# A change to a kernel

A Trainium2 kernel in raw Bass. Each change is traced through the code before it is run; then its result is given, and at the end why.

## The inputs

From the reference program:

~~~python
D_MODEL = 1024
BATCH = 1
SEQ = 256
DEPTH = 1
PLE_DIM = 256
EPS = 1e-6
RET_HEADS = 4
RET_DK = 128
RET_DV = 128
RET_CHUNK = 128
SWA_HEADS = 8
SWA_KV_HEADS = 2
SWA_GROUP = SWA_HEADS // SWA_KV_HEADS
SWA_HD = 64
WINDOW = 128
N_GROUPS = 4
EXPERTS_PER_GROUP = 8
N_EXPERTS = N_GROUPS * EXPERTS_PER_GROUP
EXPERT_FF = 256
TOP_K = 2
RET_QK = RET_HEADS * RET_DK
RET_V = RET_HEADS * RET_DV
SWA_Q = SWA_HEADS * SWA_HD
SWA_KV = SWA_KV_HEADS * SWA_HD
IN_SPLITS = (RET_QK, RET_QK, RET_V, RET_V, SWA_Q, SWA_KV, SWA_KV, D_MODEL, D_MODEL)
IN_WIDTH = sum(IN_SPLITS)
DEPTH_2 = 2
CTX_LEN = 256
GRID_W = 64
N_BRANCHES = 3
NA_HEADS = 8
NA_HEAD_DIM = 64
NA_WIDTH = NA_HEADS * NA_HEAD_DIM
NA_WIN_H = 8
NA_WIN_W = 16
GM_GROUPS = 4
GM_CHUNK = 128
GM_GROUP_DIM = 128
GM_WIDTH = GM_GROUPS * GM_GROUP_DIM
MLA_HEADS = 8
MLA_Q_RANK = 256
MLA_KV_RANK = 128
MLA_NOPE = 64
MLA_ROPE = 32
MLA_V = 64
MLA_QK = MLA_NOPE + MLA_ROPE
ROPE_AXIS_PAIRS = MLA_ROPE // 4
ROPE_THETA = 10000.0
def setup_inputs(seed=0):
    out = dict(first_inputs(seed))
    for name, value in second_inputs(seed + 1).items():
        if name != "x":
            out[name + "_2"] = value
    return out
def setup_inputs(seed=0):
    import zlib
    import numpy as np
    out = dict(_drawn_inputs(seed))
    spreads = {}
    factors = {'ret_gn_g': 3.67,
     'q_norm_g': 4.237,
     'k_norm_g': 4.325,
     'b_router_group': 3.081,
     'b_router_expert': 2.678,
     'ple_gate_norm_g': 8.0,
     'ple_norm_g': 6.32,
     'ctx_2': 3.168,
     'g_norm1_2': 8.0,
     'g_norm2_2': 5.313,
     'na_q_gain_2': 8.0,
     'na_k_gain_2': 8.0,
     'na_rpb_2': 43.308,
     'gm_ln_g_2': 8.0,
     'gm_ln_b_2': 8.0,
     'gm_b_s_2': 8.0,
     'mla_cq_gain_2': 8.0,
     'mla_ckv_gain_2': 8.0,
     'mla_w_uq_2': 2.936,
     'mla_q_gain_2': 8.0,
     'mla_k_gain_2': 8.0,
     'attn_sinks': 8.0}
    for name, (base, spread) in spreads.items():
        noise = np.random.default_rng([zlib.crc32(name.encode()), seed]).standard_normal(out[name].shape)
        drawn = base * np.exp(spread * noise) if base else spread * noise
        out[name] = jnp.asarray(drawn.astype(out[name].dtype))
    for name, factor in factors.items():
        out[name] = (out[name] * factor).astype(out[name].dtype)
    return out
~~~

## The kernel

This version passes the check below. Parts that the changes do not touch are left out, as marked.

~~~python
from contextlib import ExitStack
import numpy as np
import concourse.bass as bass
from concourse import mybir
F32 = mybir.dt.float32
F32R = mybir.dt.float32r
ALU = mybir.AluOpType
ACT = mybir.ActivationFunctionType
AX = mybir.AxisListType
P = 128
D = 1024
KD = D // P
S = 256
ST = S // P
EPS = 1e-6
NEG = -1e30
RET_H, RET_D = 4, 128
SWA_H, SWA_D, SWA_KV = 8, 64, 2
N_GROUPS, PER_GROUP, FF = 4, 8, 256
N_EXP = N_GROUPS * PER_GROUP
FT = FF // P
NA_H, NA_D = 8, 64
GRID_W, WIN_W = 64, 16
GM_G = 4
MLA_H, MLA_QK, MLA_NOPE, MLA_ROPE, MLA_V = 8, 96, 64, 32, 64
# ... lines 26 to 39 left out
N_VEC = _n
LC_G, LC_B, LC_WS, LC_BS, N_LC = 0, 512, 1024, 1536, 2048
RING = 3
SLOT = 2048
# ... lines 44 to 51 left out
N_STAT = 6
# ... lines 53 to 70 left out
        self.tiles = []
        self.tile_at = {}
        self.freed = {}
# ... lines 74 to 87 left out
        self.freed[name] = (reader, self.read[reader])
# ... lines 89 to 158 left out
    first, n = {"q": (0, 4), "cq": (4, 2), "u": (6, 4 if l == 0 else 2)}[name]
# ... lines 160 to 164 left out
    at = lambda name, n=512: w[:, C1[name]:C1[name] + n]
# ... lines 166 to 197 left out
        at = lambda name, n=512: w[:, C2[name]:C2[name] + n]
# ... lines 199 to 237 left out
def program(nc, t, out):
    plan = make_plan(t)
    ctx = ExitStack()
    with ctx:
        def sb(name, shape, dtype=F32):
            return ctx.enter_context(nc.sbuf_tensor(name, shape, dtype))
# ... lines 244 to 248 left out
        def sem(name):
            return ctx.enter_context(nc.semaphore(name))
        X = sb("X", [P, KD, 2 * S])
        HHF, HH = views("HHF", [P, 2 * SLOT], "HH", [P, KD, 2 * S])
        HLF, HL = views("HLF", [P, 2 * SLOT], "HL", [P, KD, 2 * S])
        ring = sb("ring", [P, RING, SLOT])
        A, AR = views("A", [P, 16384], "AR", [P, 16384])
        BR = sb("BR", [P, 4096])
        SQ = sb("SQ", [P, 2, 512])
        SCR, CR = views("SCR", [P, BUFS * 2 * CHUNK], "CR", [P, BUFS, 2, CHUNK])
        R = sb("R", [P, 2, 512])
        TMP = sb("TMP", [P, 2, 512])
        CST = sb("CST", [P, 3, P])
        VEC = sb("VEC", [P, N_VEC])
        LC = sb("LC", [P, N_LC])
        ROPE = sb("ROPE", [P, 2 * S + 2 * MLA_QK])
        MOD = sb("MOD", [P, 2, 48, 2])
        MA = sb("MA", [P, 2, 2, KD])
        SM = sb("SM", [P, 320])
        JUNK = sb("JUNK", [P, D])
        IDS = sb("IDS", [P, GROUPS_O], mybir.dt.int32)
        PS = ctx.enter_context(nc.psum_tensor("PS", [P, 8, 512], F32))
        IDENT, ONES, BLK = CST[:, 0, :], CST[:, 1, :], CST[:, 2, :]
# ... lines 272 to 277 left out
        NM, SUM, RIN, MX, ESINK = (SM[:, 8 * i:8 * i + N_STAT] for i in range(5))
# ... lines 279 to 285 left out
        NS2 = cut(0, KD, 512)
        RQ, RK, RV, RG = cut(0, 4, S), cut(1024, 4, S), cut(2048, ST, 512), cut(3072, 4, S)
        QK, SV, YR, YS = cut(4096, 6, S), cut(5632, ST, P), cut(5888, 4, S), cut(6912, 4, S)
# ... lines 289 to 293 left out
        HTH = AR[:, 4096:6144].rearrange("p (t n) -> p t n", t=ST)
        HTL = AR[:, 6144:8192].rearrange("p (t n) -> p t n", t=ST)
        YHI, YLO = AR[:, 8192:9216], AR[:, 9216:10240]
        GAT = AR[:, 10240:11264].rearrange("p (g t n) -> p g t n", g=2, t=ST)
        SCA = AR[:, 11264:11776].rearrange("p (b n) -> p b n", b=2)
        TW = cut(11776, 2, S)
        HID, HIDT = cut(12288, 2, S), cut(12800, 2, S)
# ... lines 301 to 307 stand in the diff
        BASE, FAR, NTH, STEPS = (BR[:, K1:K1 + 32], BR[:, K1 + 32:K1 + 64], BR[:, K1 + 64:K1 + 64 + GROUPS_O],
                                 BR[:, K1 + 64 + GROUPS_O:K1 + 64 + GROUPS_O + ENOUGH])
        IOTA = BR[:, 2 * D:2 * D + ROUNDS * P].rearrange("p (g n) -> p g n", g=ROUNDS // 2)
        RT = R[:, :, :].rearrange("p a n -> p (a n)")
        PICK = RT[:, 0:128].rearrange("p (i t e) -> p i t e", i=2, t=ST)
        BOTH = RT[:, 128:192].rearrange("p (t e) -> p t e", t=ST)
        POS, PLACE = (RT[:, at:at + 64].rearrange("p (t e) -> p t e", t=ST) for at in (192, 256))
# ... lines 315 to 320 stand in the diff
        COUNT = RT[:, 1008:1008 + GROUPS_O]
        MW = LC[:, :].rearrange("p (b n) -> p b n", b=2)
# ... lines 323 to 332 left out
        tile_ready = sem("tile_ready")
        freed = {"act": sem("tile_freed_by_act"), "dve": sem("tile_freed_by_dve")}
        phase = {e: sem(f"phase_{e}") for e in ("pe", "act", "dve")}
        act_step, dve_step = sem("act_step"), sem("dve_step")
        squares, rstd, scaled, normed = sem("squares"), sem("rstd"), sem("scaled"), sem("normed")
# ... lines 338 to 348 left out
        over_landed = [sem(f"overflow_chunk_landed{i}") for i in range(OW)]
        more_landed = [sem(f"more_overflow_landed{i}") for i in range(NW)]
# ... lines 351 to 360 stand in the diff
        y_ready, y_hi, y_lo = sem("y_ready"), sem("y_high"), sem("y_split")
        scatter_ready, scattered = sem("scatter_ready"), sem("scattered")
# ... lines 363 to 368 left out
        c_again, silu_again, mod_used, mod_step = (sem("c_loaded_again"), sem("silu_c_again"), sem("w_mod_used"),
                                                   sem("mod_step"))
# ... lines 371 to 373 left out
        router_group, router_exp, router_top = sem("router_group"), sem("router_exp"), sem("router_top")
# ... lines 375 to 413 left out
        def lane_weights(n):
            W = expert_slot(n)
# ... lines 416 to 476 left out
        def norm_items(l):
# ... lines 478 to 481 left out
            items = [([b["NK"][:, i, :]], [SQ[:, i % 2, :]], BLK, 1.0 / NA_D, [f"nak_{l}"]) for i in range(4)]
# ... lines 483 to 491 left out
        def _(sp):
            for dst, src in ((X[:, :, 0:S], t["xT"].rearrange("(k p) n -> p k n", p=P)),
                             (VEC[:, :], t["vec"]), (CST[:, :, :], t["cst"])):
                sp.dma_start(dst, src).then_inc(loaded_x, 16)
            def wait_used(n):
                kind, count = plan.block_end[plan.blocks[n][0]]
                sp.wait_ge(tile_ready if kind == "tile" else lo_done, count)
            def load_block(n, fresh=False):
# ... lines 500 to 502 left out
                sp.dma_start(ring[:, n % RING, 0:kt * cols].rearrange("p (k n) -> p k n", k=kt),
# ... lines 504 to 506 left out
            for dst, src in ((BR[:, 0:t["mask1"].shape[1]], t["mask1"]), (SM[0:1, 256:256 + 36], t["b_r"]),
                             (A[:, 14336:14336 + 2 * D], t["c_rows"]),
                             (X[:, :, S:2 * S], t["ctxT"].rearrange("(k p) n -> p k n", p=P)),
                             (ROPE[:, :], t["rope"]), (PIN, t["pT"].rearrange("(k p) n -> p k n", p=P))):
                sp.dma_start(dst, src).then_inc(loaded_in, 16)
# ... lines 512 to 514 left out
            def load_expert_chunk(n):
                r, c = divmod(n, EXP_CHUNKS)
                if n < 2:
                    for m in range(n, n + 2):
# ... lines 519 to 524 stand in the diff
                sp.dma_start(expert_slot(n)[:, 0:len(e), :], t["w_exp"][e[0]:e[-1] + 1, c].rearrange("e p n -> p e n")
                             ).then_inc(moe_landed[n % NW], 16)
            for n in range(EXPERT_CHUNKS):
                load_expert_chunk(n)
            n0 = plan.n_before_moe
            for n in range(n0, plan.block_at["w_B0gv0"]):
                if n < n0 + RING:
                    wait_expert_used(sp, EXPERT_CHUNKS - NW + min(n % RING, 1))
                load_block(n, fresh=n < n0 + RING)
            sp.wait_ge(x_ready, 2 * KD)
            sp.dma_start(BR[:, :], t["na_bias"][0]).then_inc(bias_loaded, 16)
            for n in range(plan.block_at["w_B0gv0"], len(plan.blocks)):
                load_block(n)
            for k in range(0, KD, 2):
                sp.wait_ge(x_ready, X_UPDATES - KD + k + 2)
                sp.dma_start(out[k * P:k * P + 2 * P].rearrange("(k p) n -> p k n", p=P), X[:, k:k + 2, 0:S]
                             ).then_inc(stored, 16)
            sp.wait_ge(stored, 16 * KD // 2)
# ... lines 543 to 584 left out
        def _(pe):
# ... lines 586 to 588 left out
            waits = []
# ... lines 590 to 594 left out
            def open_tile(name):
                n = plan.tile_at[name]
                if n >= ACC:
                    reader, count = plan.freed[plan.tiles[n - ACC][0]]
                    pe.wait_ge(freed[reader], count)
                return PS[:, n % ACC, :]
# ... lines 601 to 610 left out
            def split_weights():
                i = c["chunk"]
                c["chunk"] += 1
                pe.wait_ge(lo_done, i + 1)
                return chunk_views(i)[1:]
            def product(bank, w, x, k, start, stop):
                (wh, wl), (xh, xl) = w, x
                pe.matmul(bank, wh, xh, start=start, stop=False)
                pe.matmul(bank, wh, xl, start=False, stop=False)
                return pe.matmul(bank, wl, xh, start=False, stop=stop)
            def fm3(tile, T, x=None):
                bank = open_tile(tile)
                W = split_weights()
# ... lines 624 to 629 left out
            def fm3_first(tiles, T):
                banks = [open_tile(tile) for tile in tiles]
                W = [split_weights() for _ in tiles]
# ... lines 633 to 653 left out
            def tm3_small(name, n, cols, bias=None):
                W = split_weights()
                for j in range(n):
                    at = slice(j * P, j * P + P)
                    bank = open_tile(f"{name}{j}")
                    for k in range(KD):
                        if waits:
                            pe.wait_ge(normed, waits.pop(0))
                        mm = product(bank[:, 0:cols], (HH[:, k, at], HL[:, k, at]), [w[:, k, :] for w in W], k,
                                     k == 0, k == KD - 1 and bias is None)
                    if bias is not None:
                        mm = pe.matmul(bank[:, 0:cols], ONES[0:1, :], bias, start=False, stop=True)
                    mm.then_inc(tile_ready, 1)
# ... lines 667 to 741 left out
            def merge(L, n, T):
                for b in range(n):
                    yh, yl = branch_parts(b, T)
                    for hf in range(2):
                        for j in range(4):
                            fm3(f"{L}gate{b}{hf}{j}", T)
                        for j in range(4):
                            bank = open_tile(f"{L}o{b}{hf}{j}")
                            if j % 2 == 0:
                                W = split_weights()
# ... lines 752 to 786 left out
            def ret_scores(hd):
                bank = open_tile(f"ret_s{hd}")
                pe.matmul(bank[:, 0:S], RK[:, hd, 0:P], RQ[:, hd, :], start=True, stop=True)
                pe.matmul(bank[:, S:S + P], RK[:, hd, P:S], RQ[:, hd, P:S], start=True, stop=True
                          ).then_inc(tile_ready, 1)
            ret_scores(0)
            for hd in range(RET_H):
# ... lines 794 to 798 left out
                pe.matmul(bank[:, P:S], RV[:, 1, hd * P:hd * P + P], RSM[:, hd % 2, S:S + P], start=False, stop=True
                          ).then_inc(tile_ready, 1)
            pe.wait_ge(evac, 1)
            yr = YR.rearrange("p h n -> p (h n)")
            for j in range(2):
                pe.matmul(open_tile(f"ret_mean{j}"), ONES, yr[:, j * 512:j * 512 + 512], start=True, stop=True
                          ).then_inc(tile_ready, 1)
            for j in range(2):
                bank = open_tile(f"ret_var{j}")
                pe.wait_ge(varsq, j + 1)
                pe.matmul(bank, ONES, SQ[:, j, :], start=True, stop=True).then_inc(tile_ready, 1)
            next_phase()
            attention(swa_units())
            next_phase()
            merge("A", 2, S)
# ... lines 814 to 837 stand in the diff
            def gather(g, dp):
                if dp == 0:
# ... lines 840 to 847 stand in the diff
                    for j in range(ST):
                        for part in (HTH, HTL):
                            mm = pe.matmul(bank[:, i * S:i * S + S], part[:, j, d * P:d * P + P], GAT[:, g % 2, j, :],
# ... lines 851 to 860 stand in the diff
                    for kk in range(2):
                        k = 2 * q + kk
                        for h in range(LANES):
                            at = (b % 2) * P + h * LANE
                            mm = pe.matmul(GU[h * LANE:h * LANE + LANE, :], XS[:, (b // 2) % 2, k, at:at + LANE],
# ... lines 866 to 871 stand in the diff
                    mm = pe.transpose(GU[:, f * P:f * P + P], HID[:, b % 2, f * P:f * P + P], IDENT)
                mm.then_inc(hid_turned, 1)
# ... lines 874 to 879 stand in the diff
                    n = EXP_CHUNKS * b + 4 + f
                    if half == 0:
                        wait_landed(pe, n)
                    W = lane_weights(n)
                    if half and f == FT - 1:
                        mm.then_inc(moe_used, 1)
                    for h in range(LANES):
                        mm = pe.matmul(YB[half][h * LANE:h * LANE + LANE, :],
                                       HIDT[:, b % 2, f * P + h * LANE:f * P + h * LANE + LANE],
                                       W[h][:, half * 512:half * 512 + 512], start=(f == 0), stop=(f == FT - 1),
# ... lines 890 to 899 left out
            for dp in range(4):
                gather(0, dp)
            for b in range(ROUNDS):
                nxt = b // 2 + 1
# ... lines 904 to 909 stand in the diff
                down(b, 0)
                if 2 * nxt < ROUNDS:
# ... lines 912 to 914 left out
            W = weights("ple")
            for j in range(8):
                fm(W, f"ple{j}", j * P, P, lambda k: PIN[:, k, :], 2, S)
# ... lines 918 to 926 left out
            for l in range(2):
# ... lines 928 to 931 left out
                items = norm_items(l)
# ... lines 933 to 1025 left out
        def _(act):
# ... lines 1027 to 1033 left out
            def step(ins):
                c["step"] += 1
                ins.then_inc(act_step, 1)
                act.wait_ge(act_step, c["step"])
# ... lines 1038 to 1048 left out
            def bank(name):
                split(name)
                act.wait_ge(tile_ready, plan.tile_at[name] + 1)
                return bank_of(name)
# ... lines 1053 to 1083 left out
            def attention(units):
# ... lines 1085 to 1088 left out
                def expo(u):
# ... lines 1090 to 1096 left out
                    act.activation(PROB[:, g % N_P, 0:x["nk"]], score_bank(g)[:, 0:x["nk"]], ACT.Exp, bias=nm,
                                   accum_out=SUM[:, g % N_STAT:g % N_STAT + 1]).then_inc(exp_done, 1)
# ... lines 1099 to 1173 left out
            for hd in range(RET_H):
                act.activation(YR[:, hd, :], bank(f"ret_y{hd}")[:, 0:S], ACT.Copy).then_inc(freed["act"], 1)
# ... lines 1176 to 1184 left out
            next_phase()
            act.dma_start(IOTA.rearrange("p g n -> p (g n)"), t["iota"]).then_inc(iota_loaded, 16)
            merge("A", [YR, YS], BR[:, 0:KD * S].rearrange("p (k n) -> p k n", k=KD), S)
# ... lines 1188 to 1205 stand in the diff
            def copy_slots(g, dp):
                act.wait_ge(gathered, 4 * g + dp + 1)
                act.activation(XS[:, g % 2, 2 * dp:2 * dp + 2, :].rearrange("p d n -> p (d n)"), gathered_bank(g, dp),
                               ACT.Copy).then_inc(slots_copied, 1)
            def y_high(b, half):
                act.wait_ge(y_ready, 2 * b + half + 1)
                act.activation(YHI[:, half * 512:half * 512 + 512], YB[half], ACT.Copy).then_inc(y_hi, 1)
            for dp in range(4):
                copy_slots(0, dp)
            for b in range(ROUNDS):
# ... lines 1216 to 1221 stand in the diff
                    copy_slots(nxt, 2 * (b % 2))
                y_high(b, 0)
                if 2 * nxt < ROUNDS:
# ... lines 1225 to 1229 left out
            norm("n_pleg", KD, lambda k: X[:, k, 0:S], lambda k: NS[:, k, 0:S], S, 1.0 / D, lambda k: "ple7")
            norm_high(S)
            act.wait_ge(freed["act"], plan.freed["ple7"][1])
# ... lines 1233 to 1245 left out
            for l in range(2):
# ... lines 1247 to 1251 left out
                items, h0 = norm_items(l), c["hn"]
# ... lines 1253 to 1341 left out
        def _(dve):
# ... lines 1343 to 1350 left out
            def step(ins):
                c["step"] += 1
                ins.then_inc(dve_step, 1)
                dve.wait_ge(dve_step, c["step"])
# ... lines 1355 to 1360 left out
            def bank(name):
                split(name)
                dve.wait_ge(tile_ready, plan.tile_at[name] + 1)
                return bank_of(name)
            def own(name):
                dve.wait_ge(freed["dve"], plan.freed[name][1])
# ... lines 1367 to 1369 left out
            def add_square(k, T, where):
                dve.wait_ge(squares, c["squares"] + k + 1)
                ins = dve.tensor_tensor(where[:, 0, 0:T], where[:, 0, 0:T], where[:, k, 0:T], ALU.add)
# ... lines 1373 to 1383 left out
            def norm_split(T, gain, shift=None, where=NS):
# ... lines 1385 to 1390 left out
                def rest(st, k):
# ... lines 1392 to 1394 left out
                    if shift is None:
                        ins = dve.tensor_tensor(HL[:, k, at], where[:, k, at], HH[:, k, at], ALU.subtract)
                    else:
                        ins = dve.scalar_tensor_tensor(out=HL[:, k, at], in0=where[:, k, at], scalar=shift(st, k),
# ... lines 1399 to 1443 left out
            def merge(L, ys, Y, T):
# ... lines 1445 to 1450 left out
                for b in range(n):
# ... lines 1452 to 1458 left out
                    for hf in range(2):
                        for j in range(4):
# ... lines 1461 to 1463 left out
                            dve.wait_ge(freed["act"], plan.freed[gate][1])
                            ps, y = bank(name)[:, 0:T], Y[:, hf * 4 + j, 0:T]
                            dst = y if b == 0 else TMP[:, j % 2, 0:T]
                            dve.tensor_tensor(dst, SG[:, j, 0:T], ps, ALU.mult).then_inc(freed["dve"], 1)
                            own(name)
                            if b:
                                ins = dve.tensor_tensor(y, y, TMP[:, j % 2, 0:T], ALU.add)
                                if b == n - 1:
                                    c["merged"] += 1
                                    ins.then_inc(merged, 1)
# ... lines 1474 to 1476 left out
                                else:
                                    step(ins)
                            if L == "A":
# ... lines 1480 to 1531 stand in the diff
                a, b = SUMS
                step(dve.tensor_tensor(PAST, n.rearrange("p (o e) -> p o e", o=1).broadcast_to([P, ENOUGH, N_EXP]),
                                       STEPS.rearrange("p (j o) -> p j o", o=1).broadcast_to([P, ENOUGH, N_EXP]),
                                       ALU.is_gt))
                step(dve.tensor_reduce(MORE, PAST.rearrange("p j e -> p e j"), AX.X, ALU.add))
                step(dve.tensor_tensor(a[:, pad + 1:pad + 32], MORE[:, 1:32], MORE[:, 0:31], ALU.add))
                step(dve.tensor_copy(a[:, pad:pad + 1], MORE[:, 0:1]))
                for d in (2, 4, 8, 16):
# ... lines 1540 to 1545 stand in the diff
                def twice(x):
                    return x.rearrange("p (o e) -> p o e", o=1).broadcast_to([P, ST, N_EXP])
                step(dve.scalar_tensor_tensor(out=POS, in0=rank, scalar=LANE - 0.5, in1=twice(GAP), op0=ALU.is_gt,
# ... lines 1549 to 1563 stand in the diff
                step(dve.tensor_tensor(BELOW, ends, nth, ALU.is_le))
                step(dve.tensor_reduce(COUNT, BELOW, AX.X, ALU.add))
                dve.tensor_scalar(IDS[:, :], COUNT, float(EXP_CHUNKS * P), LOCAL, ALU.mult, ALU.add).then_inc(ids_ready, 1)
            def gather_matrix(g):
# ... lines 1568 to 1571 left out
                for j in range(ST):
                    step(dve.tensor_scalar(TG, IOTA[:, g, :], VALS[:, 0, j:j + 1], None, ALU.is_equal))
                    ins = dve.scalar_tensor_tensor(out=GAT[:, g % 2, j, :], in0=IOTA[:, g, :], scalar=VALS[:, 1, j:j + 1],
                                                   in1=TG, op0=ALU.is_equal, op1=ALU.add)
                    if j < ST - 1:
                        step(ins)
                ins.then_inc(gather_ready, 1)
            def scatter_matrix(b):
# ... lines 1580 to 1590 left out
                dve.scalar_tensor_tensor(out=SCA[:, b % 2, :], in0=ROWS[:, 1, :], scalar=at, in1=TW[:, 1, :],
                                         op0=ALU.is_equal, op1=ALU.add).then_inc(scatter_ready, 1)
            steps = [[(n, st) for n in range(MOD_TILES) for st in range(2 if l == 0 or n < 2 * KD else 1)]
                     for l in range(2)]
            def modulate_next(l):
# ... lines 1596 to 1606 left out
                dve.tensor_tensor_reduce(out=JUNK[:, :], in0=(MW, MW2)[l][:, n % 2, :], in1=(SC, SC2)[l][:, st, :], scale=1.0,
                                         scalar=0.0, op0=ALU.mult, op1=ALU.add,
                                         accum_out=MOD[:, l, n, st:st + 1]).then_inc(mod_step, 1)
# ... lines 1610 to 1654 left out
            for j in range(2):
                name = f"ret_mean{j}"
                at = slice(j * 512, j * 512 + 512)
                dve.scalar_tensor_tensor(out=yr[:, at], in0=bank(name), scalar=-1.0 / RET_D, in1=yr[:, at],
                                         op0=ALU.mult, op1=ALU.add).then_inc(freed["dve"], 1)
# ... lines 1660 to 1666 left out
            for hd in range(RET_H):
                r = R[:, hd // 2, (hd % 2) * S:(hd % 2) * S + S]
                step(dve.scalar_tensor_tensor(out=YR[:, hd, :], in0=YR[:, hd, :], scalar=vec("ret_g", hd), in1=r,
                                              op0=ALU.mult, op1=ALU.mult))
                dve.scalar_tensor_tensor(out=YR[:, hd, :], in0=YR[:, hd, :], scalar=vec("ret_b", hd),
                                         in1=RG[:, hd, :], op0=ALU.add, op1=ALU.mult).then_inc(ret_done, 1)
            YA = BR[:, 0:KD * S].rearrange("p (k n) -> p k n", k=KD)
            merge("A", [YR, YS], YA, S)
            for j in range(KD):
                name = f"Aout{j}"
                dve.tensor_tensor(X[:, j, 0:S], X[:, j, 0:S], bank(name)[:, 0:S], ALU.add).then_inc(freed["dve"], 1)
                own(name)
# ... lines 1679 to 1681 left out
                    modulate_next(0)
            dve.memset(TMP[:, 1, :], 0.0)
            split("n_ffn")
# ... lines 1685 to 1707 stand in the diff
                dve.tensor_tensor(YLO[:, at], YB[half], YHI[:, at], ALU.subtract).then_inc(y_lo, 1)
            for b in range(ROUNDS):
                dve.wait_ge(silu_done, b + 1)
                dve.scalar_tensor_tensor(out=HID[:, b % 2, :], in0=HID[:, b % 2, :], scalar=WSLOT[:, b % 2:b % 2 + 1],
                                         in1=GU[:, S:2 * S], op0=ALU.mult, op1=ALU.mult).then_inc(hid_done, 1)
# ... lines 1713 to 1719 left out
            for d in range(KD):
                dve.tensor_tensor(X[:, d, 0:S], X[:, d, 0:S], acc(d), ALU.add).then_inc(x_ready, 1)
# ... lines 1722 to 1727 left out
            dve.wait_ge(normed, c["normed"])
            for j in range(KD):
                split(f"pleg{j}")
                dve.wait_ge(freed["act"], plan.freed[f"pleg{j}"][1])
                dve.tensor_tensor(TMP[:, j % 2, 0:S], SG[:, j % 4, 0:S], PL[:, j, :], ALU.mult).then_inc(gate_used, 1)
                dve.wait_ge(gate_used, j + 1)
                dve.tensor_tensor(X[:, j, 0:S], X[:, j, 0:S], TMP[:, j % 2, 0:S], ALU.add).then_inc(x_ready, 1)
# ... lines 1735 to 1750 left out
            for l in range(2):
                L, b = f"B{l}", lens(l)
                T = b["T"]
                def residual(name, j, tile, last=True):
                    for s in range(T // S):
                        at = slice(s * S, s * S + S)
                        ins = dve.scalar_tensor_tensor(out=X[:, j, at], in0=bank(name)[:, at],
# ... lines 1758 to 1768 left out
                items = norm_items(l)
                mv = SM[:, 40:40 + 2 * (T // P)].rearrange("p (t s) -> p t s", s=2)
                def project(name, n=4):
                    behind = norms_behind(l, name) if name in ("q", "cq", "u") else {}
                    for j in range(n):
# ... lines 1774 to 1777 left out
                        for tile, _ in behind.get(j, []):
# ... lines 1779 to 1781 left out
                            for x, (gain, k) in zip(items[i][0], items[i][4]):
                                w = x.shape[-1]
                                ins = dve.scalar_tensor_tensor(out=x, in0=x, scalar=vec(gain, k),
# ... lines 1785 to 1792 left out
                for q_ in range(T // P):
# ... lines 1794 to 1799 left out
                    ins = dve.bn_aggr(mv[:, q_, :], SM[:, 192:198])
# ... lines 1801 to 1927 left out
    lg = np.log1p(-np.exp2(-5.0 - np.arange(RET_H)))
# ... lines 1929 to 1951 left out
        for half in range(2):
# ... lines 1953 to 2022 left out
~~~

## The check

Each version is built for the chip and then run in the instruction-level simulator with its race detector on. The run must end, and the outputs must be finite and agree with the reference within bounds. A version can fail by a data race, a semaphore race, a deadlock, NaN or inf, wrong values, a read of memory that it has not written, or a refusal by the build. The simulator fills memory that was never written with NaN and refuses most reads of bytes that still belong to an earlier tile. The race detector takes semaphore waits and drains, with what follows from them, as order. Queue order serves between TensorE's matmuls and transposes, except in the row-tile case below; on another engine it does not order a compute instruction's write after an earlier compute instruction's read, whatever the distance. It also counts as data races, when nothing orders them, two engines on one PSUM bank and 32-partition quadrant, reads included; two matmuls from different row tiles of one tiling mode into one bank and quadrant; and two Pool instructions in which different Q7 cores both read or both write the same 16 partitions, the cores being counted from each operand's start partition. A wait on an engine's compute instruction covers its earlier compute instructions. Most reads of SBUF or PSUM bytes last written under another tensor's name are refused, padding included.

## Change 1, to the kernel above

~~~diff
--- before.py
+++ after.py
@@ -301,7 +301,6 @@
         TG = A[:, 13312:13568]
         SC = cut(14336, 2, D)
         ROWS = SQ[:, :, :].rearrange("p a (b n) -> p (a b) n", b=2)
-        DIAG = JUNK[:, :].rearrange("p (v n) -> p v n", v=8)
         K0 = RET_H * 384 + SWA_H * 2 * P
         UPPER, SLOTS, LOCAL = BR[:, K0:K0 + P], BR[:, K0 + P:K0 + P + ROUNDS], BR[:, K0 + P + ROUNDS:K0 + P + ROUNDS + 1]
         K1 = K0 + P + ROUNDS + 1
@@ -315,6 +314,13 @@
         CHOSEN = RT[:, 320:448].rearrange("p (i t e) -> p i t e", i=2, t=ST)
         SUMS = [RT[:, 448:496], RT[:, 496:544]]
         MORE, GAP = RT[:, 544:576], RT[:, 576:608]
+        RX, at = {}, 0
+        for name, n in (("logits", 36 * ST), ("equal", 8 * ST), ("best", ST), ("gmax", ST), ("m1", ST), ("m2", ST),
+                        ("dist", ST), ("ratio", ST), ("gw", ST), ("s", ST), ("group", N_GROUPS * ST),
+                        ("gsub", N_GROUPS * ST), ("gexp", N_GROUPS * ST), ("e8", 8 * ST), ("rest", 8 * ST),
+                        ("first", 8 * ST), ("second", 8 * ST), ("in_group", 32 * ST)):
+            RX[name] = TMP[:, 1, at:at + n]
+            at += n
         PAST = RT[:, 608:608 + 32 * ENOUGH].rearrange("p (j e) -> p j e", j=ENOUGH)
         VALS, WSLOT = SM[:, 296:304].rearrange("p (v t) -> p v t", v=4), SM[:, 304:306]
         BELOW = RT[:, 496:496 + 32 * GROUPS_O].rearrange("p (j e) -> p j e", j=GROUPS_O)
@@ -351,10 +357,9 @@
         iota_loaded = sem("iota_loaded")
         moe_landed = [sem(f"expert_chunk_landed{i}") for i in range(NW)]
         moe_used = sem("expert_chunk_used")
-        masks_ready, ranks_ready, diag_ready, rows_ready, rows_copied, ids_ready = (
-            sem("masks_ready"), sem("ranks_ready"), sem("diag_ready"), sem("rows_ready"), sem("rows_copied"),
-            sem("overflow_ids_ready"))
-        h_turned, h_hi, h_lo = sem("h_turned"), sem("h_turned_high"), sem("h_turned_split")
+        masks_ready, ranks_ready, rows_ready, rows_copied, ids_ready = (
+            sem("masks_ready"), sem("ranks_ready"), sem("rows_ready"), sem("rows_copied"), sem("overflow_ids_ready"))
+        h_turned, h_copied = sem("h_turned"), sem("h_copied")
         gather_ready, gathered, slots_copied = sem("gather_ready"), sem("gathered"), sem("slots_copied")
         silu_done, hid_done, hid_turned, hid_copied = (sem("moe_silu"), sem("moe_hid"), sem("moe_hid_turned"),
                                                        sem("moe_hid_copied"))
@@ -519,6 +524,8 @@
                         wait_used([x for x in range(plan.n_before_moe) if x % RING == m][-1])
                 elif n < NW:
                     sp.wait_ge(tile_ready, after_router)
+                    if n >= 4:
+                        sp.wait_ge(h_turned, 2 * ST * (n - 3))
                 else:
                     wait_expert_used(sp, n - NW)
                 e = experts_of(r)
@@ -814,24 +821,33 @@
             project_out("A", S)
             norm_sums("n_ffn", KD, ns(S, NS2), S)
             h_ready(1)
-            tm3_small("router", ST, 36, SM[0:1, 256:256 + 36])
+            W = split_weights()
+            logits = [open_tile(f"router{j}")[:, 0:36] for j in range(ST)]
             for j in range(ST):
-                for d in range(KD):
-                    mm = pe.transpose(PS[:, 4 + 2 * j + d // 4, (d % 4) * P:(d % 4) * P + P],
-                                      NS2[:, d, j * P:j * P + P], IDENT)
-                    if d % 4 == 3:
-                        mm.then_inc(h_turned, 1)
+                pe.matmul(logits[j], ONES[0:1, :], SM[0:1, 256:256 + 36], start=True, stop=False)
+            for k in range(KD):
+                pe.wait_ge(normed, waits.pop(0))
+                for j in range(ST):
+                    at = slice(j * P, j * P + P)
+                    mm = product(logits[j], (HH[:, k, at], HL[:, k, at]), [w[:, k, :] for w in W], k, False, k == KD - 1)
+                    if k == KD - 1:
+                        mm.then_inc(tile_ready, 1)
+            for i in range(4 * ST):
+                if i >= 2 * ST:
+                    pe.wait_ge(h_copied, i - 2 * ST + 1)
+                j, half = i // 2 % ST, i % 2
+                for d in range(4 * half, 4 * half + 4):
+                    at = d * 2 * S + j * P
+                    mm = pe.transpose(PS[:, 4 + i % 4, (d % 4) * P:(d % 4) * P + P],
+                                      (HHF if i < 2 * ST else HLF)[:, at:at + P], IDENT)
+                mm.then_inc(h_turned, 1)
             pe.wait_ge(masks_ready, 1)
             pe.matmul(GU[:, 0:32], UPPER, BOTH[:, 0, :], start=True, stop=True)
             pe.matmul(GU[:, 32:64], UPPER, BOTH[:, 1, :], start=True, stop=False)
             pe.matmul(GU[:, 32:64], ONES, BOTH[:, 0, :], start=False, stop=True)
             pe.matmul(GU[:, 64:96], ONES, BOTH[:, 0, :], start=True, stop=False)
             pe.matmul(GU[:, 64:96], ONES, BOTH[:, 1, :], start=False, stop=True).then_inc(ranks_ready, 1)
-            pe.wait_ge(diag_ready, 1)
-            for v in range(2):
-                pe.matmul(PS[:, 1 + v, :], ONES, JUNK[:, v * 512:v * 512 + 512], start=True, stop=True
-                          ).then_inc(rows_ready, 1)
-            pe.wait_ge(h_lo, 4)
+            pe.wait_ge(h_copied, 4 * ST)
             for b in range(4):
                 pe.matmul(PS[:, 4 + b, :], TMP[:, 0, 0:P], TMP[:, 0, :], start=True, stop=False,
                           skip_group_check=True)
@@ -840,8 +856,8 @@
                     pe.wait_ge(gather_ready, g + 1)
                 if g:
                     pe.wait_ge(slots_copied, 4 * g + dp)
-                elif dp == 2:
-                    pe.wait_ge(rows_copied, 2)
+                if g == 1 and dp == 0:
+                    pe.wait_ge(rows_copied, 1)
                 bank = gathered_bank(g, dp)
                 for i in range(2):
                     d = 2 * dp + i
@@ -851,10 +867,10 @@
                                            start=(j == 0 and part is HTH), stop=(j == ST - 1 and part is HTL))
                 mm.then_inc(gathered, 1)
             def gate_up(b):
-                pe.wait_ge(slots_copied, 4 * (b // 2) + 4)
                 if b:
                     pe.wait_ge(hid_copied, b)
                 for q in range(4):
+                    pe.wait_ge(slots_copied, 4 * (b // 2) + max(q + 1, 2))
                     n = EXP_CHUNKS * b + q
                     wait_landed(pe, n)
                     W = lane_weights(n)
@@ -866,6 +882,13 @@
                                            W[h][:, kk * 512:kk * 512 + 512], start=(k == 0), stop=(k == KD - 1),
                                            tile_position=(0, h * LANE))
                     mm.then_inc(moe_used, 1)
+            def token_rows():
+                for v in range(2):
+                    for i in range(4):
+                        mm = pe.matmul(PS[:, 1 + v, i * P:i * P + P],
+                                       VALS[:, 2 * v + i // 2, i % 2:i % 2 + 1].broadcast_to([P, P]), IDENT,
+                                       start=True, stop=True)
+                    mm.then_inc(rows_ready, 1)
             def turn_hidden(b):
                 pe.wait_ge(hid_done, b + 1)
                 for f in range(FT):
@@ -874,6 +897,8 @@
             def down(b, half):
                 if half == 0:
                     pe.wait_ge(hid_copied, b + 1)
+                    if b == 0:
+                        pe.wait_ge(rows_copied, 2)
                 if b:
                     pe.wait_ge(y_lo, 2 * b - 1 + half)
                 for f in range(FT):
@@ -904,6 +929,8 @@
                 gate_up(b)
                 if b:
                     scatter(b - 1)
+                else:
+                    token_rows()
                 turn_hidden(b)
                 if 2 * nxt < ROUNDS:
                     gather(nxt, 2 * (b % 2))
@@ -1188,18 +1215,19 @@
             norm("n_ffn", KD, lambda k: X[:, k, 0:S], lambda k: NS2[:, k, 0:S], S, 1.0 / D, lambda k: f"Aout{k}")
             norm_high(S, where=NS2)
             split("router1")
-            for j in range(ST):
-                r = TMP[:, 1, j * S:j * S + S]
-                act.wait_ge(router_group, j + 1)
-                act.activation(r[:, 44:48], r[:, 40:44], ACT.Exp, accum_out=r[:, 48:49]).then_inc(router_exp, 1)
-                act.wait_ge(router_top, j + 1)
-                act.activation(r[:, 107:108], r[:, 106:107], ACT.Exp).then_inc(router_exp, 1)
-                if j == 0:
-                    for i in range(2 * ST):
-                        act.wait_ge(h_turned, i + 1)
-                        act.activation(HTH[:, i // 2, (i % 2) * 512:(i % 2) * 512 + 512], PS[:, 4 + i, :], ACT.Copy
-                                       ).then_inc(h_hi, 1)
-            for v in range(2):
+            def turned(i):
+                act.wait_ge(h_turned, i + 1)
+                act.activation((HTH if i < 2 * ST else HTL)[:, i // 2 % ST, (i % 2) * 512:(i % 2) * 512 + 512],
+                               PS[:, 4 + i % 4, :], ACT.Copy).then_inc(h_copied, 1)
+            turned(0)
+            turned(1)
+            act.wait_ge(router_group, 1)
+            act.activation(RX["gexp"], RX["gsub"], ACT.Exp).then_inc(router_exp, 1)
+            for i in range(2, 4 * ST):
+                turned(i)
+            act.wait_ge(router_top, 1)
+            act.activation(RX["ratio"], RX["dist"], ACT.Exp).then_inc(router_exp, 1)
+            def copy_rows(v):
                 act.wait_ge(rows_ready, v + 1)
                 act.activation(ROWS[:, 2 * v:2 * v + 2, :].rearrange("p v n -> p (v n)"), PS[:, 1 + v, :], ACT.Copy
                                ).then_inc(rows_copied, 1)
@@ -1216,6 +1244,9 @@
                 nxt = b // 2 + 1
                 wait_expert_used(act, EXP_CHUNKS * b + 3)
                 act.activation(HID[:, b % 2, :], GU[:, 0:S], ACT.Silu).then_inc(silu_done, 1)
+                if b == 0:
+                    for v in range(2):
+                        copy_rows(v)
                 act.wait_ge(hid_turned, b + 1)
                 act.activation(HIDT[:, b % 2, :], GU[:, 0:S], ACT.Copy).then_inc(hid_copied, 1)
                 if 2 * nxt < ROUNDS:
@@ -1480,52 +1511,55 @@
                                 modulate_next(0)
                 for j in range(4):
                     merged_rest(4 + j)
-            def columns(j):
-                r = TMP[:, 1, j * S:j * S + S]
-                return r, {n: r[:, i:i + 1] for n, i in dict(gmax=49, gw=50, best=51, m1=104, m2=105, dist=106,
-                                                             ratio=107, s=108).items()}
-            def route(j):
-                r, col = columns(j)
+            def route():
                 at = VEC_AT["priority"][0]
-                pri8, pri4 = VEC[:, at:at + 8], VEC[:, at + 4:at + 8]
-                name = f"router{j}"
-                dve.tensor_copy(r[:, 0:36], bank(name)[:, 0:36]).then_inc(freed["dve"], 1)
-                own(name)
-                def first_of_max(out, v, m, pri, tmp):
+                def per_tile(x, n):
+                    return x.rearrange("p (t o) -> p t o", o=1).broadcast_to([P, ST, n])
+                def priority(n):
+                    return VEC[:, at + 8 - n:at + 8].rearrange("p (o e) -> p o e", o=1).broadcast_to([P, ST, n])
+                def tiles(name, n):
+                    return RX[name].rearrange("p (t n) -> p t n", t=ST)[:, :, 0:n]
+                lg = RX["logits"].rearrange("p (t n) -> p t n", t=ST)
+                for j in range(ST):
+                    ins = dve.tensor_copy(lg[:, j, :], bank(f"router{j}")[:, 0:36])
+                    ins.then_inc(freed["dve"], 1)
+                own(f"router{ST - 1}")
+                def first_of_max(out, v, m, n):
                     step(dve.tensor_reduce(m, v, AX.X, ALU.max))
-                    step(dve.scalar_tensor_tensor(out=tmp, in0=v, scalar=m, in1=pri, op0=ALU.is_equal, op1=ALU.mult))
-                    step(dve.tensor_reduce(col["best"], tmp, AX.X, ALU.max))
-                    step(dve.tensor_scalar(out, tmp, col["best"], None, ALU.is_equal))
-                first_of_max(r[:, 52:56], r[:, 0:4], col["gmax"], pri4, r[:, 56:60])
-                dve.tensor_scalar(r[:, 40:44], r[:, 0:4], col["gmax"], None, ALU.subtract).then_inc(router_group, 1)
-                e8 = r[:, 64:72]
-                step(dve.tensor_scalar(e8, r[:, 4:12], r[:, 52:53], None, ALU.mult))
-                for g in range(1, N_GROUPS):
-                    step(dve.scalar_tensor_tensor(out=e8, in0=r[:, 4 + 8 * g:12 + 8 * g], scalar=r[:, 52 + g:53 + g],
-                                                  in1=e8, op0=ALU.mult, op1=ALU.add))
-                oh1, oh2 = r[:, 80:88], r[:, 88:96]
-                first_of_max(oh1, e8, col["m1"], pri8, r[:, 72:80])
-                step(dve.scalar_tensor_tensor(out=r[:, 96:104], in0=oh1, scalar=NEG, in1=e8, op0=ALU.mult, op1=ALU.add))
-                first_of_max(oh2, r[:, 96:104], col["m2"], pri8, r[:, 72:80])
-                dve.tensor_tensor(col["dist"], col["m2"], col["m1"], ALU.subtract).then_inc(router_top, 1)
-                group = r[:, 52:56].rearrange("p (g o) -> p g o", o=1).broadcast_to([P, N_GROUPS, PER_GROUP])
-                for i, oh in enumerate((oh1, oh2)):
-                    one = oh.rearrange("p (o e) -> p o e", o=1).broadcast_to([P, N_GROUPS, PER_GROUP])
-                    step(dve.tensor_tensor(PICK[:, i, j, :].rearrange("p (g e) -> p g e", g=N_GROUPS), one, group,
-                                           ALU.mult))
-                ins = dve.tensor_tensor(BOTH[:, j, :], PICK[:, 0, j, :], PICK[:, 1, j, :], ALU.add)
-                if j < ST - 1:
-                    step(ins)
-                else:
-                    ins.then_inc(masks_ready, 1)
-            def route_weights(j):
-                r, col = columns(j)
-                dve.wait_ge(router_exp, 2 * j + 2)
-                step(dve.reciprocal(col["gw"], r[:, 48:49]))
-                step(dve.tensor_scalar(col["s"], col["ratio"], 1.0, None, ALU.add))
-                step(dve.reciprocal(col["s"], col["s"]))
-                step(dve.tensor_tensor(VALS[:, 2, j:j + 1], col["s"], col["gw"], ALU.mult))
-                step(dve.tensor_tensor(VALS[:, 3, j:j + 1], VALS[:, 2, j:j + 1], col["ratio"], ALU.mult))
+                    step(dve.tensor_tensor(tiles("equal", n), v, per_tile(m, n), ALU.is_equal))
+                    step(dve.tensor_tensor(tiles("equal", n), tiles("equal", n), priority(n), ALU.mult))
+                    step(dve.tensor_reduce(RX["best"], tiles("equal", n), AX.X, ALU.max))
+                    step(dve.tensor_tensor(out, tiles("equal", n), per_tile(RX["best"], n), ALU.is_equal))
+                group, e8 = tiles("group", N_GROUPS), tiles("e8", PER_GROUP)
+                first_of_max(group, lg[:, :, 0:N_GROUPS], RX["gmax"], N_GROUPS)
+                dve.tensor_tensor(tiles("gsub", N_GROUPS), lg[:, :, 0:N_GROUPS], per_tile(RX["gmax"], N_GROUPS),
+                                  ALU.subtract).then_inc(router_group, 1)
+                of_group = group.rearrange("p t (g o) -> p t g o", o=1).broadcast_to([P, ST, N_GROUPS, PER_GROUP])
+                in_group = RX["in_group"].rearrange("p (t g e) -> p t g e", t=ST, g=N_GROUPS)
+                step(dve.tensor_tensor(in_group, lg[:, :, N_GROUPS:36].rearrange("p t (g e) -> p t g e", g=N_GROUPS),
+                                       of_group, ALU.mult))
+                step(dve.tensor_reduce(e8, in_group.rearrange("p t g e -> p t e g"), AX.X, ALU.add))
+                first, second = tiles("first", PER_GROUP), tiles("second", PER_GROUP)
+                first_of_max(first, e8, RX["m1"], PER_GROUP)
+                step(dve.scalar_tensor_tensor(out=RX["rest"], in0=RX["first"], scalar=NEG, in1=RX["e8"], op0=ALU.mult,
+                                              op1=ALU.add))
+                first_of_max(second, tiles("rest", PER_GROUP), RX["m2"], PER_GROUP)
+                dve.tensor_tensor(RX["dist"], RX["m2"], RX["m1"], ALU.subtract).then_inc(router_top, 1)
+                for i, one in enumerate((first, second)):
+                    step(dve.tensor_tensor(
+                        PICK[:, i].rearrange("p t (g e) -> p t g e", g=N_GROUPS),
+                        one.rearrange("p t (o e) -> p t o e", o=1).broadcast_to([P, ST, N_GROUPS, PER_GROUP]),
+                        of_group, ALU.mult))
+                dve.tensor_tensor(BOTH, PICK[:, 0], PICK[:, 1], ALU.add).then_inc(masks_ready, 1)
+            def route_weights():
+                dve.wait_ge(router_exp, 1)
+                step(dve.tensor_reduce(RX["gw"], RX["gexp"].rearrange("p (t n) -> p t n", t=ST), AX.X, ALU.add))
+                step(dve.reciprocal(RX["gw"], RX["gw"]))
+                dve.wait_ge(router_exp, 2)
+                step(dve.tensor_scalar(RX["s"], RX["ratio"], 1.0, None, ALU.add))
+                step(dve.reciprocal(RX["s"], RX["s"]))
+                step(dve.tensor_tensor(VALS[:, 2, :], RX["s"], RX["gw"], ALU.mult))
+                step(dve.tensor_tensor(VALS[:, 3, :], VALS[:, 2, :], RX["ratio"], ALU.mult))
             def places():
                 n = GU[:, 64:96]
                 pad = 16
@@ -1540,6 +1574,7 @@
                     step(dve.tensor_tensor(b[:, pad:pad + 32], a[:, pad:pad + 32], a[:, pad - d:pad + 32 - d], ALU.add))
                     a, b = b, a
                 upto = a[:, pad:pad + 32]
+                overflow_ids(upto)
                 step(dve.tensor_tensor(GAP, upto, MORE, ALU.subtract))
                 step(dve.scalar_tensor_tensor(out=GAP, in0=GAP, scalar=float(LANE), in1=FAR, op0=ALU.mult, op1=ALU.add))
                 rank = GU[:, 0:64].rearrange("p (t e) -> p t e", t=ST)
@@ -1549,15 +1584,9 @@
                                               op1=ALU.mult))
                 step(dve.tensor_tensor(PLACE, rank, twice(BASE), ALU.add))
                 step(dve.tensor_tensor(POS, POS, PLACE, ALU.add))
-                for i in range(2):
-                    step(dve.tensor_tensor(CHOSEN[:, i], PICK[:, i], POS, ALU.mult))
+                pos = POS.rearrange("p t (o e) -> p o t e", o=1).broadcast_to([P, 2, ST, N_EXP])
+                step(dve.tensor_tensor(CHOSEN, PICK, pos, ALU.mult))
                 step(dve.tensor_reduce(VALS[:, 0:2, :], CHOSEN, AX.X, ALU.add))
-                dve.wait_ge(mod_step, sum(c["mod"]))
-                for v in range(4):
-                    for j in range(ST):
-                        ins = dve.tensor_scalar(DIAG[:, 2 * v + j, :], IDENT, VALS[:, v, j:j + 1], None, ALU.mult)
-                ins.then_inc(diag_ready, 1)
-                return upto
             def overflow_ids(upto):
                 ends = upto.rearrange("p (o e) -> p o e", o=1).broadcast_to([P, GROUPS_O, N_EXP])
                 nth = NTH.rearrange("p (j o) -> p j o", o=1).broadcast_to([P, GROUPS_O, N_EXP])
@@ -1685,23 +1714,15 @@
             norm_split(S, lambda st, k: vec("ffn_g", k), where=NS2)
             dve.memset(TMP[:, 0, :], 0.0)
             step(dve.memset(RT[:, 448:544], 0.0))
-            for j in range(ST):
-                route(j)
-            for i in range(2 * ST):
-                at = slice((i % 2) * 512, (i % 2) * 512 + 512)
-                dve.wait_ge(h_hi, i + 1)
-                dve.tensor_tensor(HTL[:, i // 2, at], PS[:, 4 + i, :], HTH[:, i // 2, at], ALU.subtract
-                                  ).then_inc(h_lo, 1)
-            for j in range(ST):
-                route_weights(j)
+            route()
+            route_weights()
             dve.wait_ge(ranks_ready, 1)
-            upto = places()
+            places()
             dve.wait_ge(iota_loaded, 16)
             gather_matrix(0)
             gather_matrix(1)
             dve.wait_ge(rows_copied, 2)
             scatter_matrix(0)
-            overflow_ids(upto)
             def y_rest(b, half):
                 dve.wait_ge(y_hi, 2 * b + half + 1)
                 at = slice(half * 512, half * 512 + 512)
~~~

### Trace

1. Hunks in order.
   - DIAG (a view of JUNK) goes.
   - RX names are cut from `TMP[:, 1, :]`.
   - `diag_ready`, `h_hi` and `h_lo` go; `h_copied` arrives.
   - SP adds a wait on `h_turned` for chunks from 4 up.
   - PE: router loop by k with the bias first; 16 half-row turns from HHF/HLF into banks 4-7; rank matmuls lose the DIAG products.
   - gather, gate_up and down waits move; `token_rows` writes banks 1 and 2.
   - ACT: `turned(i)` copies to HTH/HTL, two Exps, `copy_rows` in round 0.
   - DVE: the route covers both token tiles at once, `overflow_ids(upto)` moves inside `places`, and CHOSEN becomes one product. The mod_step wait and DVE's HTL subtraction go.

2. RX space, ST = 2. logits take 72, equal 16, the eight two-wide names 16 (104 so far), group/gsub/gexp 24 (128), e8/rest/first/second 64 (192), in_group 64 (256). The row holds 512. TMP[:, 1] and TMP[:, 0], the zero operand, are disjoint. Nothing collides.

3. Router matmuls. The bias opens each bank with `start=True, stop=False`; products pass False, and the last one stops at k = 7. The two tiles come from two `open_tile` calls, so two banks. The Trainium skill says `first_mm` clears bits over a bank and its quadrants, so one tile cannot clear the other. `waits.pop(0)` runs 8 times, once per k. tile_ready rises for router0, then router1, on one engine.

4. Turns. i = 0..3 read HHF, 4..7 read HLF; the loop bound is `4 * ST` = 8, so step 1's count of 16 is wrong and there are eight half-rows. Bank 4 + i%4: i = 4 waits h_copied 1, i = 7 waits h_copied 4. The column `d * 2 * S + j * P` at d = 7, j = 1 is 3712, ending at 3840 of 4096; this is HH[:, 7, 128:256]. ACT writes HTH for i < 4 and HTL after. The zeroing matmuls wait h_copied 8, so banks 4-7 are free of ACT's reads.

5. Can PE read HHF where HH was written? The bytes were last written as HH and HL by `norm_split` and ACT, and the transposes name HHF and HLF. `views` stands in omitted lines, so whether these are two tensor names or one tensor seen twice cannot be decided. This stays a risk, not a finding.

6. SP wait: n = 4 needs `2*2*1` = 4, all HHF turns; n = 5 needs 8, all HLF turns. n = 6 would need 12 and never pass, but this branch holds only for n < NW. NW is omitted; the values 4 and 8 match two slots in HHF and HLF. No deadlock is shown.

7. Router on DVE. `first_of_max` steps every write before its reader. gsub reads gmax, never rewritten. `group` is kept for `of_group`. `priority(4)` starts at at+4, `priority(8)` at at, as before. The sum over in_group picks one group's eight logits. gexp is reduced after router_exp 1, ratio read after 2; ACT raises them in that order. PICK and CHOSEN are views of at most four dimensions, and ordinary SBUF operands.

8. Token rows. Out[m, n] = sum over k of VALS[k] * IDENT[k, n], that is VALS[n], with index 2v + i//2 and token tile i%2, the old DIAG order. PE already waited gather_ready, behind both writers of VALS. Bank 1 and 2: gate_up(0) at q = 3 waits slots_copied 4, so every slot copy is over. gather(1, 0) then waits rows_copied 1, and down(0, 0) waits 2.
   Is there a cycle? DVE waits rows_copied 2 before `scatter_matrix(0)`; ACT's copies need only silu(0) and rows_ready; PE reaches token_rows without hid_done. turn_hidden(0) follows. It runs through.

9. Removed mod_step wait: it guarded DIAG's use of JUNK. DIAG is gone, and no printed line in the router reads JUNK or MOD.

10. Now `overflow_ids(upto)`, moved ahead of the GAP lines. Its scratch is `BELOW = RT[:, 496:496 + 32 * GROUPS_O]`. Neighbours: SUMS[0] 448:496, SUMS[1] 496:544, MORE 544:576, GAP 576:608, PAST from 608. Is upto still whole? The loop over d in (2, 4, 8, 16) swaps four times, so `a` ends as SUMS[0] and upto is 464:496. That is below BELOW, so the ids come out right. COUNT at 1008 is past BELOW for GROUPS_O up to 16.

11. What of MORE? BELOW reaches column 545 as soon as GROUPS_O is 2. Its value is omitted, but it counts the 32-row overflow groups possible for 512 assignments: experts with 225, 225 and 62 tokens need 7 + 7 + 1 = 15, and COUNT's place at 1008 leaves room for 16 rows of 32. So BELOW covers MORE entirely. Columns 544:576 become row j = 1, experts 16..31, then row j = 2, experts 0..15, each a 0 or 1 from `ALU.is_le`.

12. Next runs `step(dve.tensor_tensor(GAP, upto, MORE, ALU.subtract))`. Before the change, MORE still held the overflow-group count per expert, since overflow_ids ran after scatter_matrix(0). Now GAP subtracts a flag belonging to another expert. Every instruction is stepped, all bytes are written and in one tensor, so no detector speaks: finite values, wrong meaning.

13. Does GAP reach the output? `POS` is (rank > LANE - 0.5) * GAP, then PLACE is added. Only assignments past an expert's first LANE places use GAP. For such an expert with MORE = 1 and flag 0, GAP is too large by LANE, so its tokens land in the next overflow group's slots, computed with another expert's weights or colliding there. An expert whose flag happens to equal MORE stays right. If no expert overflows, the damage is multiplied by zero. The inputs scale `b_router_group` by 3.081 and `b_router_expert` by 2.678, which skews the choice; with a mean of 16 assignments per expert, one popular expert passing 32 is likely, though the draws are not printed.

14. Weighing. Waits, banks and the order of rounds close on the printed lines. The HHF read under a second name would be met earlier but rests on omitted lines. The overwritten MORE is certain and silent, and shows wherever an expert overflows. The forecast is wrong output values, with a pass left possible only if no expert overflows or the flags happen to match.

Verdict before the run: it gives wrong values (chance of passing: 27 in 100).

### Result

The version passed the check.

## Why change 1 passed

A near version failed with a data race:

~~~text
RaceCondition: Single-core race (core 0)
WRITE(HHF) without proper synchronization with prior op READ(HHF) which is PE instruction #1466, but this WRITE is only synchronized with PE instructions through #1465. The current op is SDMA packets on HWDGE queue of SP (qSPDynamicHW) engines 0,1,2,3,4,5,6,7,8,9,10,11,12,13,14,15 (#42 on engine 0).
Prior Instruction I-2847 :  PE Matmult out=[dt.float32@PS_set+2048:[[4096, 128], [1, 128]]] in=[dt.float32@CST_set:[[384, 128], [1, 128]], dt.float32@HHF_set:[[4096, 128], [1, 128]]] start_tensor_calc=True stop_tensor_calc=True is_transpose=True tile_size=(128, 128) tile_position=(0, 0) 
[cut]
~~~

From that version to this one:

~~~diff
--- before.py
+++ after.py
@@ -525,4 +525,6 @@
                 elif n < NW:
                     sp.wait_ge(tile_ready, after_router)
+                    if n >= 4:
+                        sp.wait_ge(h_turned, 2 * ST * (n - 3))
                 else:
                     wait_expert_used(sp, n - NW)
~~~

The easiest place to break was the reuse of HHF and HLF. The old transposes read NS2; the new ones read `(HHF if i < 2 * ST else HLF)[:, at:at + P]`, after the last router product. SP's existing wait, `sp.wait_ge(tile_ready, after_router)`, covers those products but none of the turns behind them.

The near version lacks only `sp.wait_ge(h_turned, 2 * ST * (n - 3))`. Its message names an SP DMA writing HHF against PE #1466, while the order reaches #1465. The read is a transpose from HHF offset 0 into PS offset 2048, which is bank 4 at 512 values a bank: i = 0, d = 0, the first turn. Likely #1465 is the last router product.

With the line, chunk 4 waits for 4, the four HHF turns, and chunk 5 for 8, which adds the four HLF turns. `mm.then_inc(h_turned, 1)` sits on the last transpose of each half-row; the checker counts such a wait as covering PE's earlier instructions, and the PSUM page has matmuls complete in program order. The rule, from the check and the message, is that a DMA write needs a wait covering another engine's earlier reads. That chunk 4 lies in HHF and chunk 5 in HLF is likely, since `expert_slot` is left out.

On a chip. No chip run of this version is shown, and a pass in the simulator leaves that open.

The trace in hindsight. Step 13 went wrong. It says a popular expert passing 32 "is likely" and turns that into wrong outputs, without working out the flags. Row 1 of BELOW is `upto <= 1` and row 2 is `upto <= 2`, taking NTH to count from 0 as its use implies. If at most one overflow group exists, every flag over MORE is 1, so the one expert that needs GAP subtracts the right value; if none exists, POS multiplies GAP by zero. Harm needs at least two groups, suitably placed.

Steps 11 and 12 stand if GROUPS_O is at least 3 (at 2, BELOW ends at column 560 and covers only half of MORE), which COUNT's place at 1008 makes likely. Step 12's "Every instruction is stepped" is not exact: the write of IDS only raises `ids_ready`. The passing version then still overwrites MORE before GAP reads it; how many overflow groups the checked inputs make is not printed. Step 14's "certain" holds for the overwrite only; its "shows wherever an expert overflows" is false when there is a single overflow group.

Step 6 checked the new wait for deadlock and matched its counts to slots in HHF and HLF, but did not say that without it the DMA could overwrite what the turns still read. Step 5's question, can PE read HHF where HH was written, was settled by the pass for these transposes; whether these are two tensor names was not. Step 1's 16 turns are eight, as step 4 corrected.

To carry over. When a buffer that a DMA later refills gains a new last reader, check that the refill waits for that reader and not just for the earlier one. When scratch overwrites a live value, work out the values left there before forecasting a wrong output.
